# A change to a kernel

A Trainium2 kernel in raw Bass. Each change is traced through the code before it is run; then its result is given, and at the end why.

## The inputs

From the reference program:

~~~python
D_MODEL = 1024
BATCH = 1
SEQ = 256
DEPTH = 1
PLE_DIM = 256
DIFF_HEADS = 4
DIFF_HEAD_DIM = 64
DIFF_WIDTH = DIFF_HEADS * 2 * DIFF_HEAD_DIM
MOBA_HEADS = 8
MOBA_HEAD_DIM = 64
MOBA_WIDTH = MOBA_HEADS * MOBA_HEAD_DIM
MOBA_BLOCK = 256
MOBA_TOPK = 3
ROT_DIM = 16
ROPE_THETA = 500000.0
Q_CHUNK = 128
N_BRANCHES = 2
IN_COLS = 4 * DIFF_WIDTH + 4 * MOBA_WIDTH + N_BRANCHES * D_MODEL
EPS = 1e-6
SUBLN_EPS = 1e-5
D_MIX = D_MODEL
HEAD_DIM = 64
NSA_HEADS = 8
NSA_KV_HEADS = 2
NSA_WIDTH = NSA_HEADS * HEAD_DIM
KV_W = NSA_KV_HEADS * HEAD_DIM
CONV_GROUPS = 8
CONV_WIDTH = D_MIX - NSA_WIDTH
CONV_K = 3
CMP_BLK = 32
CMP_STRIDE = 16
SEL_BLK = 64
SEL_TOPN = 8
WINDOW = 512
Q_BLK = 64
FORCE_SCORE = 1e4
REL_BUCKETS = 32
REL_MAX_DIST = 128
PEER_HEADS = 8
PEER_NKEYS = 128
PEER_EXPERTS = PEER_NKEYS * PEER_NKEYS
PEER_QDIM = 128
PEER_TOPK = 16
PEER_CHUNK = 128
IN_COLS_2 = sum(IN_SIZES)
SPLIT_POINTS = tuple(int(v) for v in np.cumsum(IN_SIZES)[:-1])
def setup_inputs(seed=0):
    out = dict(first_inputs(seed))
    for name, value in second_inputs(seed + 1).items():
        if name != "x":
            out[name + "_2"] = value
    return out
def setup_inputs(seed=0):
    import zlib
    import numpy as np
    out = dict(_drawn_inputs(seed))
    spreads = {}
    factors = {'norm_g': 4.678,
     'lambda_k1': 6.171,
     'lambda_q2': 6.301,
     'lambda_k2': 2.765,
     'subln_g': 8.0,
     'ln_ffn_g_2': 4.019,
     'cmp_pe_k_2': 8.0,
     'cmp_pe_v_2': 3.416,
     'norm_attn_g_2': 4.507,
     'norm_conv_g_2': 4.831}
    for name, (base, spread) in spreads.items():
        noise = np.random.default_rng([zlib.crc32(name.encode()), seed]).standard_normal(out[name].shape)
        drawn = base * np.exp(spread * noise) if base else spread * noise
        out[name] = __import__('jax').numpy.asarray(drawn.astype(out[name].dtype))
    for name, factor in factors.items():
        out[name] = (out[name] * factor).astype(out[name].dtype)
    return out
~~~

## The kernel

This version passes the check below. Parts that the changes do not touch are left out, as marked.

~~~python
from contextlib import ExitStack
import numpy as np
import concourse.bass as bass
from concourse import mybir
F32 = mybir.dt.float32
F32R = mybir.dt.float32r
BF16 = mybir.dt.bfloat16
U32 = mybir.dt.uint32
ALU = mybir.AluOpType
ACT = mybir.ActivationFunctionType
AX = mybir.AxisListType.X
P = 128
T = 256
TT = T // P
D = 1024
KC = D // P
DH = 64
HEADS = 8
# ... lines 19 to 30 left out
TILE_STEPS = 12
SOFT_STEP = 2 * TILE_STEPS + 2
TOPK_STEPS = SOFT_STEP + 3
CMP_N, CMP_PAD = (T - 32) // 16 + 1, 32
RING = 4
HSLOT = D // 2
TRI = P + T
V_MODS = 4
MODS_A, MODS_O, MODS_B, MODS_C = 23, 26, 34, 40
OUT1_MODS = {1: 23, 3: 24, 5: 25}
FILL1 = [f"{n}{b}" for n, k in (("dg", 4), ("mg", 4), ("ga", 8), ("gb", 8)) for b in range(k)]
# ... lines 42 to 48 stand in the diff
    steps = [("norm", 0)]
    fill, mod = list(FILL1), list(range(2 * V_MODS, MODS_A))
    for n in FIRST1:
        steps += [("proj", n)] + {"dq1": [("small",)], "dq3": [("cact",)], "dk2": [("lam",)],
                                     "mk0": [("mod", 4)], "mk2": [("mod", 5)]}.get(n, [])
    fill = [("proj", n) for n in FILL1]
    steps += [("scores", 0), ("scores", 1), ("soft", 0), fill.pop(0), ("soft", 1), fill.pop(0)]
    for p in range(8):
        steps.append(("turn", p))
        if p + 2 < 8:
            steps.append(("scores", p + 2))
        steps += [fill.pop(0), ("mod", mod.pop(0))]
        if p + 2 < 8:
            steps.append(("soft", p + 2))
        if p < 7:
            steps += [fill.pop(0)] + [("subh", p - 5)] * (p >= 5) + [("pv", p)] + [("subln",)] * (p == 4)
            steps += [fill.pop(0)] + ([("subh", 2)] if p == 6 else []) + [("mod", mod.pop(0))]
        else:
# ... lines 67 to 100 stand in the diff
    assert not mod
    order = []
    for s in steps:
        k = {"proj": SLOTS_OF.get(s[-1], 1), "ple": 2, "merge": 8, "out1": 8, "gate": 8,
             "cmpk": 1, "cmpv": 1, "out2": 8, "wq": 8}.get(s[0], 0)
        order += [(s, i) for i in range(k)]
    return steps, order
STEPS, SLOTS = plan()
NSLOT = len(SLOTS)
SLOT_AT = {}
for _n, (_s, _i) in enumerate(SLOTS):
    SLOT_AT.setdefault(_s, _n)
SPLIT = {_n: _k for _k, _n in enumerate(n for n, (s, _) in enumerate(SLOTS) if s[0] not in ("ple", "cmpk", "cmpv"))}
NSPLIT = len(SPLIT)
SLOT_OF_SPLIT = {_k: _n for _n, _k in SPLIT.items()}
FILLERS = {("wq",): 15}
POOL_TILES = 48
LAST_MODS = [54 + 8 * i for i in range(8)]
QUADS = T // 4
COPY_LAG = 4
GRP = 16
# ... lines 122 to 133 left out
for _name, _w in (("ident", P), ("perm", P), ("cos", T), ("sin", T), ("mask", TRI), ("iota", P),
                  ("valid", TT), ("rev", TRI)):
# ... lines 136 to 138 left out
def block_program(nc, x_t, p_t, params, consts, weights, c_rows, mods, w2k, w2v, pe, keys, u_t, v_rows, final_rows,
                  bias_one, c_dram, bias_dram, g_dram, out_t):
    with ExitStack() as ctx:
# ... lines 142 to 146 left out
        arena = sb("arena", [P, P, T])
# ... lines 148 to 159 left out
        mod = sb("mod", [P, 48])
# ... lines 161 to 163 left out
        small = sb("small", [P, 64])
# ... lines 165 to 171 left out
        eps_c = sb("eps_c", [P, 3])
# ... lines 173 to 176 left out
        def flat(a, n):
            return arena[:, a:a + n, :].rearrange("p a b -> p (a b)")
        QK, RAW, DV, MV, SIL, SIG, OT = 0, 16, 32, 36, 40, 48, 64
        SC, PT, EX, SQ, MERGED, PLE, PTOK, TAB, MSK, REL = 72, 78, 88, 94, 102, 110, 118, 120, 122, 124
        SHEET, NQ, KS, KW, KCW, VCW, NV, CONV = 0, 16, 20, 21, 22, 25, 28, 30
# ... lines 182 to 198 left out
        sheet = flat(SHEET, 8).rearrange("p (h j) -> p h j", h=HEADS)
# ... lines 200 to 260 left out
        sheet_in = sem("sheet_in")
# ... lines 262 to 270 left out
        a_done = sem("a_done")
        a_read = sem("a_read")
# ... lines 273 to 288 left out
        x1_ready = sem("x1_ready")
# ... lines 290 to 310 left out
        turn_done = sem("turn_done")
# ... lines 312 to 364 left out
        for s in STEPS:
# ... lines 366 to 382 left out
            elif k in ("cmpk", "cmpv"):
                a_order += [s + (0,)]
            elif k in ("cmpk1", "cmpv1"):
# ... lines 386 to 392 left out
        AT = {s: n for n, s in enumerate(a_order)}
        rope_blocks = [n for n in FIRST1 if n[1] in "qk" and n[0] in "dm"]
        VT = {s: n for n, s in enumerate(v_order)}
        NA, NVB = len(a_order), len(v_order)
        squares_at, n = {}, 4
        for s in STEPS:
            if s[0] == "csq" or s[0] == "pv" and s[1] > 8:
                n += 1
                squares_at[("conv", s[1]) if s[0] == "csq" else ("attn", (s[1] - 9) // 2)] = n
        NORM_BASE = {0: 0, 2: 8, 3: 16}
        def filled(*s):
            return AT[s] + 1
        def part_of(kind, c):
            return {"merge": (blk(OT + c), (sub_gated, c + 1) if c < 4 else (o_ready, c - 3),
                              (a_done, filled("proj", "gb7"))),
                    "out1": (blk(MERGED + c), (merged_ready, c + 1), (v_done, VT["merge", 14 + c // 4] + 1)),
                    "gate": (xres[:, c, :], (v_read, VT["out1", c] + 1),
                             half_free[SPLIT[SLOT_AT["out1",]] + KC - 1, int(c >= 4)]),
                    "out2": (blk(OT + c), (o_ready, 4 + c + 1), (a_done, filled("proj", "cb3")))}[kind]
# ... lines 412 to 415 left out
            return 16 * (n // RING + 1) + (16 // RING) * more
        def freer(n):
            s, i = SLOTS[n]
            k = s[0]
            if k == "ple":
                return a_done, filled(*s, 4 * i + 3)
            return a_done, filled(*s, 0)
# ... lines 423 to 429 stand in the diff
        for k in range(NSPLIT):
            s, i = SLOTS[SLOT_OF_SPLIT[k]]
            if s[0] == "merge":
                half_free[k, 0] = v_done, VT[s + (2 * i,)] + 1
                half_free[k, 1] = v_done, VT[s + (2 * i + 1,)] + 1
                continue
            last = i == SLOTS_OF.get(s[-1], 1) - 1 or s[0] != "proj"
# ... lines 437 to 441 left out
            elif s[0] in ("wq", "gate"):
                half_free[k, 1] = a_done, filled(*s, i)
# ... lines 444 to 447 left out
            elif s[1] in ROWS:
                half_free[k, 1] = a_done, filled(*s, TT - 1)
            else:
                half_free[k, 1] = a_done, filled(*s)
        NHALF = n_half
        first_wq = SPLIT[SLOT_AT[("wq",)]]
        first_2 = SPLIT[SLOT_AT[("proj", "nq0")]]
# ... lines 455 to 469 stand in the diff
                return {0: -1, 2: first_2 + 1, 3: first_wq + 1}[s[1]]
            if s == ("mix", 0):
                return first_wq - KC + 1
            if s[0] == "proj":
                return SPLIT[SLOT_AT[s]] + (2 if s[1] in ("dq0", "nq0") else SLOTS_OF.get(s[1], 1))
            return -1
        def ahead_in(s, job):
            pair = s[0] in ("out2", "wq") and job == 0
            return min(SPLIT[SLOT_AT[s]] + job + 1 + pair, NSPLIT - 1)
        block = ctx.enter_context(nc.Block())
        @block.sync
        def _(sp):
            def load_slot(n):
                if n >= RING:
                    if n - RING in SPLIT:
                        k = SPLIT[n - RING]
# ... lines 486 to 504 left out
            first2 = SLOT_AT[("proj", "nq0")]
# ... lines 506 to 525 left out
            with sp.Fori(spill_from // RING, (spill_from + QUADS) // RING) as it:
                for s in range(RING):
                    n = it * RING + s
                    load_tile(u_t, NSLOT, s, n, ((lo1_done, NSPLIT + n - RING + 1),))
                    if s % 2:
                        sp.wait_ge(g_read, n - spill_from + 1)
                        at = (it * 2 + s // 2 - spill_from // 2) * (8 * GRP)
# ... lines 533 to 550 left out
        def _(pe_):
# ... lines 552 to 555 left out
            def take_a(n):
                nonlocal filled_a
                filled_a = n
                if n >= 2:
                    pe_.wait_ge(a_read, n - 1)
# ... lines 561 to 568 left out
            def fill_wait(count):
# ... lines 570 to 574 left out
                pe_.wait_ge(a_read, n - 1)
# ... lines 576 to 638 left out
            def rope_turn(b):
                pe_.wait_ge(small_in, 16 * 8)
                pe_.wait_ge(a_read, filled("proj", rope_blocks[b]))
                out = take_v(VT[("rope", rope_blocks[b])])
                mm(out, perm, blk(RAW + b), True, True).then_inc(v_done, 1)
            pending = []
            for s in STEPS:
                kind = s[0]
                fill_wait(FILLERS.get(s, 0))
                if kind == "small":
# ... lines 649 to 651 left out
                    mm(psum[0:HEADS, 6, 0:TRI], rel, rel_c[0:33, 0:TRI], True, True).then_inc(rel_done, 1)
# ... lines 653 to 667 left out
                elif kind == "proj" and s[1] in ROWS:
                    jobs, width, cols = ROWS[s[1]]
                    k0, slots = SPLIT[SLOT_AT[s]], SLOTS_OF.get(s[1], 1)
                    take, at, done = (take_v, VT, v_done) if jobs == 4 else (take_a, AT, a_done)
# ... lines 672 to 674 left out
                    for x in range(2 * slots):
                        half = half_ready(k0 + x // 2, x % 2)
                        for j in range(jobs):
                            if x == 0 and j == 2:
                                while pending:
                                    rope_turn(pending.pop(0))
                            if x == 0:
                                out[j] = take(at[s + (j,)])
# ... lines 683 to 695 left out
                elif kind == "proj":
                    base = 0 if s[1] in FIRST1 + FILL1 else 8
                    if s[1] in ("dq0", "nq0"):
                        split_pair(AT[s], SPLIT[SLOT_AT[s]], lambda c, base=base: pe_.wait_ge(h_ready, base + c + 1))
                    elif s[1] not in ("dq1", "nq1"):
                        split_projection(AT[s], SPLIT[SLOT_AT[s]], lambda c, base=base: pe_.wait_ge(h_ready, base + c + 1))
                    if s[1] in rope_blocks:
                        pending.append(rope_blocks.index(s[1]))
                        if len(pending) > 1:
                            rope_turn(pending.pop(0))
                elif kind == "gates":
                    pe_.wait_ge(a_read, filled("proj", "gt"))
# ... lines 708 to 711 left out
                elif kind == "scores":
                    p = s[1]
                    while pending:
                        rope_turn(pending.pop(0))
                    if p < 8:
                        pe_.wait_ge(rope_done, 16)
                        pe_.wait_ge(v_read, VT[("proj", "mv", 3)] + 1)
                        base = QK if p < 4 else QK + 8
# ... lines 720 to 726 stand in the diff
                        pe_.wait_ge(max_done, 4 * (p - 1))
                    out = scb(p)
                    for m in range(2):
                        r = slice(DH * m, DH * m + DH)
                        mm(out[:, m, 0:P], q[r, 0:P], k[r, 0:P], True, True)
                        last = mm(out[:, m, P:TRI], q[r, P:T], k[r, :], True, True)
                    last.then_inc(scores_done, 1)
                elif kind == "turn":
# ... lines 735 to 746 left out
                    last.then_inc(turn_done, 1)
                elif kind == "pv":
# ... lines 749 to 754 left out
                    if p < 4:
                        v = flat(DV, 4).rearrange("p (i n) -> p i n", i=TT)
                        mm(out, v[:, 0, P * p:P * p + P], pt[:, 0, 0:T], True, False)
                        last = mm(out[:, P:T], v[:, 1, P * p:P * p + P], pt[:, 0, T:TRI], False, True)
                    elif p < 8:
                        v = flat(MV, 4).rearrange("p (i n) -> p i n", i=TT)
                        for i in range(TT):
                            for m in range(2):
                                o, at = out[DH * m:DH * m + DH, P * i:T], P * (p - 4) + DH * m
                                last = mm(o, v[:, i, at:at + DH], pt[:, m, T * i:T + P * i], i == 0, i == 1)
                    else:
                        pe_.wait_ge(a_read, filled("proj", "nv", TT - 1))
                        v = flat(NV, 2).rearrange("p (i n) -> p i n", i=TT)
                        for m in range(2):
                            mm(out[DH * m:DH * m + DH, :], bd[:, m, (p - 8) // 2, :], cpt[:, m, :], True, False)
                        for w, pp in ((0, pt_of(p - 1)), (1, pt)):
                            for i in range(TT):
                                for m in range(2):
                                    o, at = out[DH * m:DH * m + DH, P * i:T], P * w + DH * m
                                    last = mm(o, v[:, i, at:at + DH], pp[:, m, T * i:T + P * i], False, w == 1 and i == 1)
                    last.then_inc(a_done, 1)
                elif kind == "subln":
                    for j in range(2):
                        pe_.wait_ge(osq_done, 2 * j + 2)
                        take_a(AT[s + (j,)])
                        mm(psum[:, AT[s + (j,)] % 2, :], ones[:, :], flat(SQ + 2 * j, 2), True, True).then_inc(a_done, 1)
# ... lines 781 to 785 left out
                elif kind == "merge":
                    pe_.wait_ge(max_done, 32)
                    for nb in range(KC):
                        k = SPLIT[SLOT_AT[s]] + nb
# ... lines 790 to 798 left out
                elif kind in ("out1", "out2"):
                    if kind == "out2":
                        split_pair(VT["out2", 0], first_wq - KC, part_ready("out2"), take_v, v_done, (1,))
                    for nb in range(2 if kind == "out2" else 0, KC):
                        split_projection(VT[s + (nb,)], SPLIT[SLOT_AT[s]] + nb, part_ready(kind), take_v, v_done)
                elif kind == "gate":
                    for nb in range(KC):
                        split_projection(AT[s + (nb,)], SPLIT[SLOT_AT[s]] + nb, part_ready(kind))
                elif kind == "cmpk":
                    pe_.wait_ge(a_read, filled("proj", "vc"))
                    pe_.wait_ge(cmp_in, 16 * 4)
                    w1s = [slot_ready(SLOT_AT[(n,)]) for n in ("cmpk", "cmpv")]
                    outs = [take_a(AT[n, 0]) for n in ("cmpk", "cmpv")]
# ... lines 812 to 818 left out
                elif kind in ("cmpk1", "cmpv1"):
                    s = (kind[:4],)
                    which = 0 if kind == "cmpk1" else 1
                    pe_.wait_ge(a_read, filled(*s, 0))
                    out = take_a(AT[s + (1,)])
                    if which == 0:
                        for g in range(2):
                            last = mm(out[DH * g:DH * g + DH, 0:CMP_PAD], w2s[0], h1[0][:, g, :], True, True)
                    else:
                        for r in range(4):
                            for g in range(2):
                                last = mm(out[32 * r:32 * r + 32, DH * g:DH * g + DH], h1[1][:, g, :], w2s[1],
# ... lines 831 to 837 stand in the diff
                    for i in range(TT):
                        for r in range(4):
                            for g in range(2):
                                at = (i * 4 + r) * CMP_PAD
                                last = mm(psum[:, 6 + g, at:at + CMP_PAD], blk(NQ + r)[DH * g:DH * g + DH, P * i:P * i + P],
                                          kct[DH * g:DH * g + DH, :], True, True)
                    last.then_inc(cmp_step, 1)
# ... lines 845 to 851 left out
                elif kind == "mix":
                    branch = ("conv", "attn")[s[1]]
# ... lines 854 to 857 left out
                elif kind == "wq":
                    split_pair(AT["wq", 0], first_wq, lambda c: pe_.wait_ge(h_ready, 16 + c + 1))
                    for nb in range(2, KC):
                        split_projection(AT[s + (nb,)], SPLIT[SLOT_AT[s]] + nb,
                                         lambda c: pe_.wait_ge(h_ready, 16 + c + 1))
                elif kind == "route":
                    pe_.wait_ge(peer_in, 16)
                    pe_.wait_ge(v_read, NVB)
                    for x in range(4):
                        i, first = x // 2, 4 * (x % 2)
                        if x >= 2:
                            pe_.wait_ge(key_read, x - 1)
                        for j in range(4):
                            for m in range(2):
                                hd = first + j
                                pe_.wait_ge(a_read, filled("wq", hd))
# ... lines 874 to 877 left out
            def u_tile(s, n, first):
# ... lines 879 to 896 left out
            pe_.wait_ge(a_read, NA)
# ... lines 898 to 901 left out
            for k in range(3):
                for i in range(TT):
                    at = ((k % 2) * TT + i) * P
# ... lines 905 to 986 left out
        def _(act):
            def empty(n, dst, func=ACT.Copy, cols=None, **kw):
                act.wait_ge(a_done, n + 1)
                src = abuf(n) if cols is None else abuf(n)[:, 0:cols]
                nc.scalar.activation(dst, src, func, **kw).then_inc(a_read, 1)
# ... lines 992 to 1012 left out
            def high_u(s, n, first):
                for b in range(2):
# ... lines 1015 to 1021 left out
                    at = b * HSLOT
# ... lines 1023 to 1029 left out
            def norm_square(k, c):
# ... lines 1031 to 1034 left out
                if k and c == 0:
                    act.wait_ge(a_done, filled(*{2: ("subln", 1), 3: ("mix", 1)}[k]))
# ... lines 1037 to 1046 left out
            for s in STEPS:
# ... lines 1048 to 1052 left out
                if kind in WIDE:
                    for j in range(KC):
# ... lines 1055 to 1057 left out
                        if kind == "merge" and j == 0:
                            nc.scalar.activation(blk(SIG + 8, 8), blk(SIG + 8, 8), ACT.Sigmoid).then_inc(gates_ready, 1)
# ... lines 1060 to 1066 left out
                if kind == "lam":
                    act.wait_ge(lam_step, 2)
                    nc.scalar.activation(small[:, 2:4], small[:, 0:2], ACT.Exp).then_inc(cact_ready, 1)
# ... lines 1070 to 1072 left out
                elif kind == "norm":
# ... lines 1074 to 1082 left out
                    if k == 2:
                        nc.scalar.activation(small[:, 56:58], eps_c[:, 0:2], ACT.Sqrt)
                        act.wait_ge(both_ssq, 1)
                        nc.scalar.activation(std[:, :], psum[:, 6, 0:T], ACT.Sqrt, scale=1.0 / D, bias=eps_c[:, 2:3])\
                            .then_inc(both_std, 1)
                    else:
                        empty(AT[s + ("ssq",)], std[:, :], ACT.Sqrt, scale=1.0 / D, bias=eps_c[:, 0:1])
# ... lines 1090 to 1096 left out
                    first = {0: 0, 2: 8, 3: 16}[k]
                    for c in range(KC):
                        act.wait_ge(t_ready, first + c + 1)
                        if c == 0 and k:
                            act.wait_ge(*((a_done, filled("gate", 7)) if k == 2 else (v_done, VT["out2", 7] + 1)))
                        t = blk(NTMP[k] + c)
                        if k:
                            sh = (0 if k == 2 else 24) + c
                            nc.scalar.activation(h_hi[:, c, :], t, ACT.Identity, bias=mod[:, sh:sh + 1]).then_inc(th_done, 1)
                        else:
                            nc.scalar.activation(h_hi[:, c, :], t, ACT.Copy).then_inc(th_done, 1)
                elif s == ("x1", 0):
                    act.wait_ge(x1_ssq, 1)
                    act.wait_ge(x_ready, KC)
                    nc.scalar.activation(blk(PLE), psum[:, 7, 0:T], ACT.Sqrt, scale=1.0 / D, bias=eps_c[:, 0:1])\
                        .then_inc(x1_std, 1)
                elif kind == "proj" and s[1] in ("dv", "mv"):
                    pass
                elif kind == "gates":
                    act.wait_ge(a_done, AT[s] + 1)
                    nc.scalar.activation(gsig[:, :, :], abuf(AT[s]).rearrange("p (i n) -> p i n", i=TT)[:, :, 0:24],
                                         ACT.Sigmoid).then_inc(a_read, 1)
# ... lines 1119 to 1125 stand in the diff
                    for g in range(2):
                        src = abuf(AT[s])[DH * g:DH * g + DH, :]
                        nc.scalar.activation(win[0:DH, g, :], src, ACT.Copy)
                        last = nc.scalar.activation(win[DH:P, g, 0:T - 1], src[:, 1:T], ACT.Copy)
                    last.then_inc(a_read, 1)
                elif kind == "proj":
# ... lines 1132 to 1137 stand in the diff
                elif kind == "soft":
                    p = s[1]
                    if p >= 2:
                        act.wait_ge(turn_done, p - 1)
                    for m in range(2):
                        for i in range(TT):
                            cols = slice(0, P) if i == 0 else slice(P, TRI)
# ... lines 1145 to 1149 left out
                    if p in (7, 15):
                        nc.scalar.activation(small[:, 58:60], eps_c[:, 0:2], ACT.Silu if p == 7 else ACT.Sqrt)
                elif kind == "turn":
                    p = s[1]
                    act.wait_ge(turn_done, p + 1)
                    if p >= 3:
                        act.wait_ge(a_done, filled("pv", p - 3) if p < 11 else filled("pv", (p - 3) | 1))
                    if p == 7:
                        nc.scalar.activation(small[:, 58:60], eps_c[:, 0:2], ACT.Sigmoid)
                    m = 1 if p < 4 else 2
                    nc.scalar.activation(pt_of(p)[:, 0:m, :], turned[:, 0:m, :], ACT.Copy).then_inc(pt_done, 1)
                elif kind == "pv":
                    p = s[1]
                    if p == 9:
                        act.wait_ge(mod_done, MODS_B)
                    empty(AT[s], blk(OT + (p if p < 8 else 4 + (p - 9) // 2)))
                    if p < 4:
                        act.wait_ge(a_read, filled("pv", p))
                        act.wait_ge(a_done, filled("norm", 0, "ssq"))
                        square(blk(OT + p), blk(SQ + p), osq_done)
                    if p > 8:
                        act.wait_ge(a_read, filled("pv", p))
                        act.wait_ge(x1_ssq, 1)
                        square(blk(OT + 4 + (p - 9) // 2), blk(SQ + 4 + (p - 9) // 2), osq_done)
                elif kind == "subln":
                    for j in range(2):
                        n = AT[s + (j,)]
                        act.wait_ge(a_done, n + 1)
                        nc.scalar.activation(flat(SQ + 2 * j, 2), psum[:, n % 2, :], ACT.Sqrt, scale=1.0 / P,
                                             bias=eps_c[:, 1:2]).then_inc(a_read, 1)
                    nc.scalar.activation(small[:, 56:58], eps_c[:, 0:2], ACT.Exp)
                elif kind == "ple":
                    act.wait_ge(mod_done, MODS_A)
# ... lines 1183 to 1190 left out
                elif kind in ("cmpk", "cmpv"):
# ... lines 1192 to 1198 left out
                    nc.scalar.activation(h1[which][:, :, 0:CMP_N], hid[:, 0:2, :], ACT.Gelu_apprx_tanh, bias=pebias[which]).then_inc(a_read, 1)
                elif kind in ("cmpk1", "cmpv1"):
# ... lines 1201 to 1203 left out
                    else:
# ... lines 1205 to 1210 left out
                        last.then_inc(a_read, 1)
# ... lines 1212 to 1214 left out
                elif kind == "csq":
                    b = s[1]
                    act.wait_ge(a_done, filled("gates"))
                    act.wait_ge(conv_done, b + 1)
                    square(blk(OT + b), blk(SQ + b), osq_done)
                elif kind == "cmps":
                    act.wait_ge(cmp_vec, 4)
                    nc.scalar.activation(flat(CSC, 2), flat(CSC, 2), ACT.Exp, scale=SCALE).then_inc(cmp_exp, 1)
# ... lines 1223 to 1229 left out
                elif kind == "route":
                    for n in range(2):
                        high_u(n, n, True)
                    for x in range(4):
                        i, first = x // 2, 4 * (x % 2)
# ... lines 1235 to 1274 left out
            first = POOL_TILES + COPY_LAG
# ... lines 1276 to 1294 left out
            def high_v(s, n, first, halves=(0, 1)):
                for b in halves:
# ... lines 1297 to 1303 left out
                    at = b * HSLOT
# ... lines 1305 to 1343 left out
            def row_square(k):
                act.wait_ge(x3_ready, k + 1)
                nc.scalar.activation(flat(28 + 2 * k, 2), x_rows[:, k // 2, half_of(k % 2)], ACT.Square,
                                     accum_out=small[:, 16 + k:17 + k]).then_inc(row_squared, 1)
            def row_root(i):
                act.wait_ge(row_ssq, i + 1)
                nc.scalar.activation(small[:, 22 + i:23 + i], small[:, 20 + i:21 + i], ACT.Sqrt, scale=1.0 / D,
                                     bias=eps_c[:, 0:1]).then_inc(row_std, 1)
# ... lines 1352 to 1358 left out
        def _(pool):
# ... lines 1360 to 1363 left out
            def load_mod(m):
                dst, b = mod_at(m)
                if m in (MODS_A, MODS_O, MODS_B):
                    pool.wait_ge(mod_done, m)
                elif not any(first <= m <= first + 3 for first in (0, MODS_A, MODS_O, MODS_B)):
                    pool.wait_ge(mod_done, m if m >= MODS_C else m - 3)
# ... lines 1370 to 1372 left out
            for s in STEPS:
                kind = s[0]
                if s == ("norm", 2):
                    pool.wait_ge(x_ready, KC)
                    pool.wait_ge(squared, 2 * KC - 1)
                    m = blk(MERGED + KC - 1)
# ... lines 1379 to 1387 left out
                    for j in range(KC):
                        while k_lo <= ahead_in(s, j):
                            src = ring[:, SLOT_OF_SPLIT[k_lo] % RING, HSLOT:D]
                            low(k_lo, (2 * k_lo + 1) % 4, src, 2 * k_lo + 2, lo1_done)
                            k_lo += 1
                elif kind == "mod":
                    m = s[1] + 3
# ... lines 1395 to 1414 stand in the diff
                    b = rope_blocks.index(s[1])
                    pool.wait_ge(small_in, 16 * 8)
                    pool.wait_ge(a_read, filled(*s))
                    nc.gpsimd.tensor_tensor(blk(QK + b), blk(RAW + b), cos_t, ALU.mult).then_inc(cos_done, 1)
                    if s[1] == "mq0":
                        pool.wait_ge(cact_ready, 2)
                        pool.dma_start(c_dram, c_act[0:1, :]).then_inc(cact_out, 16)
                    if s[1] in LOAD_AT:
                        load_mod(LOAD_AT.index(s[1]))
                    if s[1] == "dq2":
                        pool.wait_ge(rel_read, 1)
                        pool.dma_start(bias_one[0], bias_rows).then_inc(sheet_in, 16)
                elif kind == "soft" and s[1] >= 4:
# ... lines 1428 to 1432 left out
                    for m in range(2):
                        for i in range(TT):
                            cols = slice(0, P) if i == 0 else slice(P, TRI)
# ... lines 1436 to 1439 left out
                elif kind == "norm" and s[1] == 2:
                    nc.gpsimd.memset(blk(BD, 3), 0.0).then_inc(zero_set, 1)
                    for m in range(MODS_O, MODS_O + 2):
                        load_mod(m)
                elif s == ("proj", "mv"):
                    for m in range(2 * V_MODS, 2 * V_MODS + 3):
                        load_mod(m)
                elif kind == "ple":
# ... lines 1448 to 1453 stand in the diff
                elif kind == "z":
                    b = s[1]
                    pool.wait_ge(a_read, filled("proj", f"ch{b}"))
                    nc.gpsimd.tensor_tensor(blk(CONV + 4 + b), blk(CONV + 4 + b), blk(CONV + 8 + b), ALU.mult)\
                        .then_inc(z_done, 1)
                elif kind == "cgate":
                    b = s[1]
                    pool.wait_ge(conv_step, 3 * b + 3)
                    pool.wait_ge(a_read, filled("proj", f"cb{b}"))
                    pool.wait_ge(mod_done, MODS_B)
# ... lines 1464 to 1482 left out
            load_mod(MODS_C)
            for a in range(POOL_TILES, POOL_TILES + QUADS, 4):
                if a + 2 in LAST_MODS[1:]:
                    load_mod(MODS_C + LAST_MODS.index(a + 2))
# ... lines 1487 to 1501 left out
        def _(dve):
# ... lines 1503 to 1505 left out
            def inverse(std_value, ready):
                dve.wait_ge(a_read, std_value)
# ... lines 1508 to 1536 left out
            v.memset(eps_c[:, 1:2], SUBLN_EPS).then_inc(const_set, 1)
# ... lines 1538 to 1559 left out
            for s in STEPS:
# ... lines 1561 to 1567 left out
                if kind == "small":
                    dve.wait_ge(rel_done, 1)
                    v.tensor_scalar(bias_rows, psum[0:HEADS, 6, 0:TRI], 1.0 / SCALE, None, ALU.mult).then_inc(rel_read, 1)
                elif kind == "lam":
                    for j in range(2):
                        a, b = pcol("lam", 128 * j, 64), pcol("lam", 128 * j + 64, 64)
                        v.tensor_tensor_reduce(s_sb[:, 2048 + 64 * j:2112 + 64 * j], a, b, 1.0, 0.0, ALU.mult, ALU.add,
                                               small[:, j:j + 1]).then_inc(lam_step, 1)
                    dve.wait_ge(cact_ready, 2)
                    v.tensor_tensor(small[:, 4:5], small[:, 3:4], small[:, 2:3], ALU.subtract).then_inc(lam_step, 1)
                    dve.wait_ge(lam_step, 3)
                    v.tensor_scalar(small[:, 5:6], small[:, 4:5], -LAM_INIT, None, ALU.add).then_inc(lam_step, 1)
                    v.tensor_scalar(small[:, 6:7], pcol("subln_g"), 1.0 - LAM_INIT, None, ALU.mult).then_inc(lam_step, 1)
# ... lines 1581 to 1584 left out
                elif kind == "norm":
# ... lines 1586 to 1594 left out
                    if k == 2:
                        dve.wait_ge(h_ready, 8)
                        dve.wait_ge(x_ready, 8)
                        dve.wait_ge(a_done, filled("gate", KC - 1))
# ... lines 1599 to 1607 left out
                    first = {0: 0, 2: 8, 3: 16}[k]
                    for c in range(KC + 1):
# ... lines 1610 to 1615 left out
                        if c:
                            dve.wait_ge(th_done, first + c)
# ... lines 1618 to 1626 left out
                elif s == ("x1", 0):
                    dve.wait_ge(x1_std, 1)
                    v.reciprocal(blk(PLE + 1), blk(PLE)).then_inc(x1_rstd, 1)
                    dve.wait_ge(x1_rstd, 1)
                elif kind == "x1":
                    for c in (s[1] - 1,):
                        v.scalar_tensor_tensor(xres[:, c, :], blk(MERGED + c), pcol("final_g", c), blk(PLE + 1),
                                               ALU.mult, ALU.mult).then_inc(x1_ready, 1)
# ... lines 1635 to 1653 left out
                elif kind == "scores":
# ... lines 1655 to 1658 left out
                    if p == 0:
                        dve.wait_ge(sheet_in, 16)
                    if p == 8:
                        dve.wait_ge(sheet_in, 48)
# ... lines 1663 to 1669 left out
                elif kind == "soft":
# ... lines 1671 to 1677 left out
                    if p < 4:
                        e = ex_of(p)
                        v.tensor_scalar(rs[:, 2:4], rs[:, 2:4], small[:, 5:6], None, ALU.mult).then_inc(lam_scaled, 1)
# ... lines 1681 to 1691 left out
                    elif p >= 8:
                        j, br = (p - 8) // 2, 1 + p % 2
                        g = gsig[:, :, :].rearrange("p i (h b) -> p h i b", b=3)[:, j:j + 5:4, :, br]
                        dve.wait_ge(a_read, filled("gates"))
                        rr = rs.rearrange("p (m i) -> p m i", m=2)
                        v.tensor_tensor(rr, rr, g, ALU.mult).then_inc(gated_done, 1)
                elif kind == "pv" and 4 <= s[1] < 8:
                    for p in {6: (4, 5, 6), 7: (7,)}.get(s[1], ()):
                        dve.wait_ge(a_read, filled("pv", p))
                        dve.wait_ge(gates_ready, 4)
                        v.tensor_tensor(blk(OT + p), blk(OT + p), blk(SIL + p), ALU.mult).then_inc(o_ready, 1)
                elif kind == "subh":
                    hd = s[1]
                    dve.wait_ge(a_read, filled("subln", hd // 2))
# ... lines 1706 to 1738 left out
                elif kind == "gate":
# ... lines 1740 to 1745 left out
                    for nb in range(KC):
# ... lines 1747 to 1751 left out
                        dve.wait_ge(a_read, filled(*s, nb))
                        v.tensor_tensor(blk(PLE + nb), blk(PLE + nb), blk(SIG + nb), ALU.mult).then_inc(ple_step, 1)
                        dve.wait_ge(ple_step, nb + 1)
                        v.tensor_tensor(blk(MERGED + nb), xres[:, nb, :], blk(PLE + nb), ALU.add).then_inc(x_ready, 1)
                elif kind == "cmpk":
                    v.memset(flat(CBIAS, 2), NEG).then_inc(const_set, 1)
                    dve.wait_ge(const_set, 3)
                    dve.wait_ge(sheet_in, 48)
                    v.tensor_copy(cbias[:, 0, :, 0:CMP_N - 8], sheet[:, :, P + 31:T:16])
                    v.tensor_copy(cbias[:, 1, :, 0:CMP_N], sheet[:, :, 31:T:16]).then_inc(cmp_vec, 1)
                elif kind == "cmps":
# ... lines 1763 to 1780 left out
                    for i in range(TT):
                        g = gsig[:, i, :].rearrange("p (h b) -> p h b", b=3)[:, :, 0]
                        dve.wait_ge(a_read, filled("gates"))
# ... lines 1784 to 1848 left out
            for i in range(TT):
                dve.wait_ge(key_read, 2 * i + 2)
                at = TILE_STEPS * i
                mh = [(m, hd) for m in range(2) for hd in range(HEADS)]
                for _ in best16([scores_of(i)[:, m, hd, :] for m, hd in mh], [top_v[:, m, hd, :] for m, hd in mh],
                                [top_i[:, m, hd, :] for m, hd in mh]):
                    at += 1
                    dve.wait_ge(topk_step, at)
# ... lines 1857 to 1865 left out
                dve.wait_ge(topk_step, at)
                cands = s_sb[:, n * i:n * i + n].rearrange("p (h c) -> p h c", h=HEADS)
                for _ in best16([cands[:, hd, :] for hd in range(HEADS)], [best_v[:, i, hd, :] for hd in range(HEADS)],
                                [best_i[:, hd, :] for hd in range(HEADS)]):
                    at += 1
                    dve.wait_ge(topk_step, at)
                v.tensor_single_scalar(best_p[:, 0, :, :], best_i[:, :, :], 4, ALU.logical_shift_right)
                v.tensor_single_scalar(best_p[:, 1, :, :], best_i[:, :, :], 15, ALU.bitwise_and).then_inc(topk_step, 1)
                dve.wait_ge(topk_step, at + 1)
                v.tensor_copy(best_f, best_p[:, :, :, :]).then_inc(topk_step, 1)
                dve.wait_ge(topk_step, at + 2)
# ... lines 1877 to 1889 left out
                dve.wait_ge(topk_step, at + 3)
            at = 2 * TILE_STEPS
            best = best_v[:, :, :, :].rearrange("p i h k -> p (i h) k")
            v.tensor_copy(gsum[:, 0, :], best[:, :, 0]).then_inc(topk_step, 1)
            dve.wait_ge(topk_step, at + 1)
# ... lines 1895 to 1898 left out
            dve.wait_ge(topk_step, at + 3)
            v.reciprocal(gsum[:, 2, :], gsum[:, 1, :]).then_inc(topk_step, 1)
            dve.wait_ge(topk_step, at + 4)
# ... lines 1902 to 2007 left out
            def row_inverse(i):
                dve.wait_ge(row_std, i + 1)
                v.reciprocal(small[:, 24 + i:25 + i], small[:, 22 + i:23 + i]).then_inc(row_rstd, 1)
# ... lines 2011 to 2060 left out
def stream(x):
    w1, w2 = x["w_in"][0], x["w_in_2"][0]
    heads = [0, 4, 1, 5, 2, 6, 3, 7]
    at = np.cumsum([0, 512, 128, 128, 128, 128, 128, 128, 24, 512, 512, 512])
# ... lines 2065 to 2069 left out
    nq = w2[:, :512].reshape(D, 8, DH)[:, heads].reshape(D, 512)
# ... lines 2071 to 2099 left out
        elif k in ("cmpk", "cmpv"):
# ... lines 2101 to 2106 left out
def kernel(**inputs):
# ... lines 2108 to 2147 left out
    bias_dram = nc.dram_tensor("bias_rows", (P, HEADS, TRI), F32, kind="Internal").ap()
# ... lines 2149 to 2154 left out
~~~

## The check

Each version is built for the chip and then run in the instruction-level simulator with its race detector on. The run must end, and the outputs must be finite and agree with the reference within bounds. A version can fail by a data race, a semaphore race, a deadlock, NaN or inf, wrong values, a read of memory that it has not written, or a refusal by the build. The simulator fills memory that was never written with NaN and refuses most reads of bytes that still belong to an earlier tile. The race detector takes semaphore waits and drains, with what follows from them, as order. Queue order serves between TensorE's matmuls and transposes, except in the row-tile case below; on another engine it does not order a compute instruction's write after an earlier compute instruction's read, whatever the distance. It also counts as data races, when nothing orders them, two engines on one PSUM bank and 32-partition quadrant, reads included; two matmuls from different row tiles of one tiling mode into one bank and quadrant; and two Pool instructions in which different Q7 cores both read or both write the same 16 partitions, the cores being counted from each operand's start partition. A wait on an engine's compute instruction covers its earlier compute instructions. Most reads of SBUF or PSUM bytes last written under another tensor's name are refused, padding included.

## Change 1, to the kernel above

~~~diff
--- before.py
+++ after.py
@@ -42,7 +42,6 @@
 FILL2 = ["cc0", "ch0", "cc1", "ch1", "cb0", "cc2", "ch2", "cb1", "cc3", "ch3", "cb2", "cb3"]
 FIRST1 = [f"{n}{b}" for n in ("dq", "dk") for b in range(4)] + ["dv"] \
     + [f"{n}{b}" for n in ("mq", "mk") for b in range(4)] + ["mv"]
-FIRST2 = [f"nq{b}" for b in range(4)] + ["kc", "vc", "ks", "kw", "nv", "gt"]
 SLOTS_OF = {"dv": 4, "mv": 4, "nv": 2}
 ROWS = {"dv": (4, 512, T), "mv": (4, 512, T), "nv": (2, T, T)}
 def plan():
@@ -67,34 +66,37 @@
             steps += [("subh", 3), ("pv", p)]
     assert not fill
     assert not mod
-    mod = list(range(MODS_O, MODS_C))
+    side = [("mod", m) for m in range(MODS_O, MODS_B)] + [("x1", c) for c in range(1, 9)] \
+        + [("mod", m) for m in range(MODS_B, MODS_C)]
     steps += [("ple",), ("merge",), ("out1",), ("gate",)]
-    steps += [("norm", 2)]
-    for i, n in enumerate(FIRST2):
-        steps += [("proj", n)]
-        for k in {"nq0": (), "nq1": (0,), "nv": (7, 8), "gt": ()}.get(n, (i - 1,)):
-            steps += [("x1", k)] * (k < 9) + ([("mod", mod.pop(0))] if k else [])
+    steps += [("norm", 2), ("proj", "nq0"), ("proj", "nq1"), ("x1", 0)]
+    for step in ("gt", "ks", ("gates",), ("scores", 8), "kw", ("soft", 8), ("scores", 9), "kc", ("soft", 9), "vc",
+                 ("turn", 8), ("scores", 10), "nq2", ("cmpk",), ("cmpv",), ("soft", 10), "nq3", ("cmpk1",), ("cmpv1",),
+                 "nv", ("cmps",)):
+        steps += [step] if isinstance(step, tuple) else [("proj", step), side.pop(0)]
+        steps += [side.pop(0)] if step == "nv" else []
     fill = [("proj", n) for n in FILL2]
-    steps += [("scores", 8), ("gates",), ("scores", 9), ("soft", 8), fill.pop(0), ("soft", 9), ("cmpk",), ("cmpv",),
-              ("turn", 8), ("scores", 10), fill.pop(0), ("cmpk1",), ("cmpv1",), ("soft", 10), fill.pop(0), ("cmps",)]
     for p in range(9, 16):
-        steps += {10: [("z", 0), ("z", 1)], 12: [("z", 2)], 14: [("z", 3)]}.get(p, [])
+        steps += {10: [("z", 0)], 11: [("z", 1)], 13: [("z", 2)], 14: [("z", 3)]}.get(p, [])
         steps.append(("turn", p))
         if p + 2 < 16:
             steps.append(("scores", p + 2))
-        if p < 15:
-            steps.append(("mod", mod.pop(0)))
+        steps.append(side.pop(0))
         if p + 2 < 16:
             steps.append(("soft", p + 2))
-        steps += {10: [("conv", 0)], 11: [("cgate", 0), ("conv", 1)], 12: [("csq", 0)], 13: [("conv", 2), ("cgate", 1)],
-                  14: [("conv", 3), ("csq", 1)], 15: [("cgate", 2), ("csq", 2)]}.get(p, [])
+        steps += {10: [("conv", 0)], 11: [("conv", 1)], 12: [("cgate", 0)], 13: [("conv", 2), ("csq", 0), ("cgate", 1)],
+                  14: [("conv", 3), ("csq", 1)], 15: [("cgate", 2)]}.get(p, [])
+        if p == 14:
+            steps.append(side.pop(0))
         steps.append(fill.pop(0))
         if p == 9:
             steps.append(("cmpt",))
-        if p in (9, 12):
-            steps.append(fill.pop(0))
+        if p < 14:
+            steps += [side.pop(0), fill.pop(0)]
         if p in (9, 11, 13):
             steps.append(("pv", p))
+    assert not side
+    steps.append(("csq", 2))
     steps += [("cgate", 3), ("csq", 3), ("pv", 15), ("mix", 0)]
     assert not fill
     steps += [("mix", 1), ("out2",), ("norm", 3), ("wq",), ("route",)]
@@ -423,7 +425,9 @@
         def mod_at(m):
             if m >= MODS_C:
                 return flat(120, 4), 4
-            first, at = [x for x in ((0, MERGED), (MODS_A, RAW), (MODS_O, SIG + 8), (MODS_B, MERGED)) if x[0] <= m][-1]
+            if m >= MODS_B:
+                return flat((SIG + 8, SIG + 12, PLE + 2, PLE + 6)[(m - MODS_B) % 4], 4), (m - MODS_B) % 4
+            first, at = [x for x in ((0, MERGED), (MODS_A, RAW), (MODS_O, SIG + 8)) if x[0] <= m][-1]
             return flat(at + 4 * ((m - first) % 4), 4), (m - first) % 4
         half_free = {}
         n_half = 0
@@ -455,15 +459,11 @@
         AFTER = {"gate": first_2, "out2": first_wq}
         WIDE = ("merge", "out1", "gate", "out2", "wq")
         def ahead(s):
-            if s in (("soft", 8), ("soft", 9)):
-                return SPLIT[SLOT_AT[("proj", "cc0")]]
             if s[0] == "soft":
                 later = [x for x in STEPS[STEPS.index(s):] if x[0] == "proj"]
+                if s[1] in (8, 9, 10):
+                    return SPLIT[SLOT_AT[later[0]]]
                 return ahead(later[0]) if later else -1
-            if s == ("scores", 9):
-                return SPLIT[SLOT_AT[("proj", "cc0")]]
-            if s == ("proj", "gt"):
-                return SPLIT[SLOT_AT[("proj", "cc0")]]
             if s[0] == "norm" and s[1] == 0:
                 return 1
             if s[0] == "norm":
@@ -720,7 +720,7 @@
                         b = p % 4
                         q, k = blk(base + b), blk(base + 4 + b)
                     else:
-                        pe_.wait_ge(a_read, filled("proj", "kw"))
+                        pe_.wait_ge(a_read, max(filled("proj", f"nq{(p - 8) // 2}"), filled("proj", ("ks", "kw")[p % 2])))
                         pe_.wait_ge(v_read, VT["out1", KC - 1] + 1)
                         q, k = blk(NQ + (p - 8) // 2), blk(KS if p % 2 == 0 else KW)
                     if p >= 2:
@@ -831,7 +831,7 @@
                                           True, True)
                     last.then_inc(a_done, 1)
                 elif kind == "cmps":
-                    pe_.wait_ge(a_read, filled("cmpk", 1))
+                    pe_.wait_ge(a_read, max(filled("cmpk", 1), filled("proj", "nq3")))
                     pe_.wait_ge(pt_done, 9)
                     pe_.wait_ge(x1_std, 1)
                     pe_.wait_ge(both_std, 1)
@@ -1119,7 +1119,6 @@
                 elif kind == "proj" and s[1] == "nv":
                     for j in range(TT):
                         empty(AT[s + (j,)], blk(NV + j))
-                    nc.scalar.activation(small[:, 58:60], eps_c[:, 0:2], ACT.Sigmoid)
                 elif kind == "proj" and s[1] in ("kc", "vc"):
                     act.wait_ge(a_done, AT[s] + 1)
                     win = win_of(0 if s[1] == "kc" else 1)
@@ -1132,6 +1131,8 @@
                     if s[1] == "ga0":
                         act.wait_ge(rope_done, 16)
                     empty(AT[s], blk(dest[s[1]]))
+                    if s[1] == "gt":
+                        nc.scalar.activation(small[:, 58:60], eps_c[:, 0:2], ACT.Sigmoid)
                     if s[1] in ("gb2", "gb3", "gb4", "gb5"):
                         pair = blk(SIL + 2 * (int(s[1][2]) - 2), 2)
                         nc.scalar.activation(pair, pair, ACT.Silu).then_inc(gates_ready, 1)
@@ -1395,20 +1396,13 @@
                     if s[1] >= 2 * V_MODS and not any(first <= m < first + 3 for first in (MODS_A, MODS_O, MODS_B, MODS_C)):
                         load_mod(m)
                 elif s == ("gates",):
-                    pool.wait_ge(x1_ready, KC)
                     pool.wait_ge(t_ready, 2 * KC)
                     pool.wait_ge(squared, 2 * KC)
                 elif s == ("proj", "dg0"):
                     pool.wait_ge(sheet_in, 16)
                     pool.dma_start(bias_dram.rearrange("p h j -> p (h j)"),
                                    bias_one.rearrange("a h j -> a (h j)").to_broadcast([P, HEADS * TRI])).then_inc(sheet_in, 16)
-                elif s == ("proj", "vc"):
-                    pool.wait_ge(sheet_in, 32)
-                    pool.wait_ge(turn_done, 8)
-                    skew = bass.AP(bias_dram.tensor, bias_dram.offset + P - 1,
-                                   [[HEADS * TRI - 1, P], [TRI, HEADS], [1, T]])
-                    pool.dma_start(sheet, skew).then_inc(sheet_in, 16)
-                elif s == ("cmpk",):
+                elif s == ("x1", 1):
                     for m in range(MODS_B, MODS_B + 3):
                         load_mod(m)
                 elif kind == "proj" and s[1] in rope_blocks:
@@ -1448,6 +1442,11 @@
                     pool.wait_ge(rope_done, 16)
                     for m in range(MODS_A, MODS_O):
                         load_mod(m)
+                    pool.wait_ge(sheet_in, 32)
+                    pool.wait_ge(turn_done, 8)
+                    skew = bass.AP(bias_dram.tensor, bias_dram.offset + P - 1,
+                                   [[HEADS * TRI - 1, P], [TRI, HEADS], [1, T]])
+                    pool.dma_start(sheet, skew).then_inc(sheet_in, 16)
                 elif s == ("proj", "nq1"):
                     pool.wait_ge(h_ready, 16)
                     load_mod(MODS_O + 2)
~~~

### Trace

1. Hunks in order.
- FIRST2 is deleted, and `plan()` gets a new order for gt, ks, kw, kc, vc, nq2, nq3, nv, scores/soft 8 to 10, cmp steps, z/conv/cgate/csq, x1 and mod.
- `mod_at` sends mods 34 to 39 to blocks 56-59, 60-63, 112-115 and 116-119 instead of MERGED (102-117).
- `ahead` gets new limits for soft 8, 9 and 10.
- PE `scores` p>=8 waits on nq and ks/kw by name; `cmps` adds nq3.
- ACT moves the dummy Sigmoid into `small[:, 58:60]` from nv to gt.
- Pool drops `x1_ready` in gates, moves the skew DMA from vc to ple, and moves the first MODS_B loads from cmpk to ("x1", 1).

2. Do the lists empty? `side` holds 8 mods + 8 x1 + 6 mods = 22. Pops: eight strings (gt, ks, kw, kc, vc, nq2, nq3, nv), one more after nv, seven in the loop, one at p=14, five for p=9..13: 22. `fill` has 12: seven plus five. Both asserts hold.

3. Unrolled: gt mod26, ks mod27, gates, scores 8, kw mod28, soft 8, scores 9, kc mod29, soft 9, vc mod30, turn 8, scores 10, nq2 mod31, cmpk, cmpv, soft 10, nq3 mod32, cmpk1, cmpv1, nv mod33 x1_1, cmps. Then p=9: x1_2, cc0, cmpt, x1_3, ch0, pv 9; p=12: x1_8, cgate 0, ch2, mod34, cb1; p=13: mod35, mod36; p=14: mod37, mod38; p=15: mod39.

4. Is each conv input ready in order? z0 follows ch0, z1 (p=11) follows ch1 (p=10), z2 (p=13) follows ch2 (p=12), and z3 (p=14) follows ch3 (p=13). cgate 0 follows cb0 (p=11), cgate 1 follows cb1, cgate 2 follows cb2 and cgate 3 follows cb3. Each conv b precedes cgate b, and each csq b follows cgate b, so `conv_done, b + 1` can be met. `squares_at` is computed from STEPS: attn0 5, attn1 6, conv0 7, attn2 8, conv1 9, conv2 10, conv3 11, attn3 12. ACT issues squares in that order.

5. Scores. p=8 waits max(nq0, ks); p=9 nq0, kw; p=10 nq1, ks; p=12 nq2; p=14 nq3. All of these projections stand earlier in STEPS, nq3 before scores 14 by far. `a_read` rises in AT order, so the max covers both. Each scores also waits `v_read` of out1.

6. cmps now waits for max(cmpk 1, nq3). nq3 precedes cmpk1, so the larger value is cmpk 1. Banks 6 and 7 are covered by `pt_done` 9 (turn 8), `x1_std` and `both_std`; no turn lies between turn 8 and cmps. Turn 8's own waits are left out; soft 8 on ACT follows x1 0, as before.

7. The weight ring. Relative slots: nq0 0, nq1 1, gt 2, ks 3, kw 4, kc 5, vc 6, nq2 7, cmpk 8, cmpv 9, nq3 10, nv 11-12, cc0 13. nq0 and nq1 remain adjacent for `split_pair`; cmpk and cmpv are adjacent for the two `take_a` calls. At nq2, `ahead` is nq3: slot 10 needs slot 6 (vc) converted, which is done. At nv, `ahead` reaches cc0: slot 13 needs slot 9, freed by `a_done` of cmpv 0, which PE did earlier. Could a soft run too far ahead? soft 8 reaches kc, soft 9 reaches vc, soft 10 reaches nq3, each already allowed by the preceding proj (+1). soft 11 reaches ch0, whose split buffer was last used by nv slot 1, issued earlier on PE. No cycle.

8. Mod loads in the O group. norm 2 loads 26 and 27; nq1 loads 28 after `h_ready` 16. mod26 loads 29, no wait, slot 3 (68-71), behind the same `h_ready` wait. mod27 loads 30 after `mod_done` 27; mod30 loads 33 after 30; mods 31 to 33 would load 34 to 36 and are excluded. ACT pv 9 and Pool cgate wait `mod_done` MODS_B = 34 before touching OT.

9. Mod loads in the B group. ("x1", 1) follows mod33. load 34 waits `mod_done` 34, so blocks 56-63, last holding mods 30 and 31, are read. 35 and 36 follow behind that wait. mod34 loads 37 (116-119) without a wait of its own; mod35 loads 38 after 35, mod36 loads 39 after 36. Slot indices are still (m-34)%4, so per-slot counts do not change. Can Pool hang here? DVE reaches mod33 needing only earlier steps, and 33 was loaded at mod30.

10. Are 112-119 free? PLE+2..7 is last read by the DVE add that gives `x_ready`; Pool waits `x_ready` KC at norm 2. PTOK (118-119) was used in ple, whose PE work precedes gate, and `x_ready` follows the gate evacuation. PLE and PLE+1 (110, 111) hold x1's root and reciprocal until x1_8; the new slots start at 112.

11. x1_ready removal. It kept MERGED for x1 while MODS_B went to 102-117. Now mods no longer land in 102-109, so x1_8 at p=12 reads intact MERGED blocks. xres is written after DVE's wait on `a_done` of gate 7.

12. Skew DMA at ple. `sheet` is blocks 0-7. Before: dq2 gives `sheet_in` 16, dg0 gives 32; the wait 32 and the result 48 are unchanged. `turn_done` 8 covers score matmuls 0 to 7, the last readers of QK. turn 7 needs only earlier steps, so Pool does not close a cycle. Does the norm 2 scratch NTMP[2] lie in 0-7? Its value is left out; the `h_ready` 16 wait before loading mod 28 into 64-67 suggests OT, though it proves nothing. No printed line between ple and scores 8 writes 0-7.

13. ACT dummy Sigmoid at gt writes `small[:, 58:60]`, read by nobody printed. The gates Sigmoid and soft Exp get their tables from the build.

14. CBIAS, CSC, BD and the cpt buffers have addresses in left-out lines. Old MODS_B did not cover 56-63 or 118-119, so a hidden buffer there is the remaining risk. cmpk's memset of CBIAS now comes before mods 32 and 33; a block in 64-71 would matter too. Space remains elsewhere: 8-15 and 42-55 are named by no live constant at that time.

15. Tail: pt ring: turn 11 waits pv 9, turn 13 pv 11, turn 15 pv 13, each earlier in STEPS. Mods 26 to 39 are all done before mix 1, out2 and norm 3. `load_mod(MODS_C)` waits `mod_done` 40, met by mod39.

16. Weighing: no printed line gives a fault. The riskiest new access is the MODS_B loads into 56-63 and 112-119, closed by `pool.wait_ge(mod_done, m)` at m=34 and `pool.wait_ge(x_ready, KC)`. The early write of `sheet` comes second, closed by `pool.wait_ge(turn_done, 8)`. The forecast is a pass, with doubt left for the hidden block addresses.

Verdict before the run: it passes the check (chance of passing: 73 in 100).

### Result

The version passed the check. It also gave the right result on a Trainium2 chip.

## Why change 1 passed

A near version failed with a data race:

~~~text
RaceCondition: Single-core race (core 0)
WRITE(arena) without proper synchronization with prior op READ(arena) which is PE instruction #2231, but this WRITE is only synchronized with PE instructions through #2224.
Prior Instruction I-4065 :  PE Matmult out=[dt.float32@psum_set+3168:[[4096, 128], [1, 32]]] in=[dt.float32@arena_set+13056:[[32768, 64], [1, 32]], dt.float32@arena_set+4864:[[32768, 64], [1, 128]]] start_tensor_calc=True stop_tensor_calc=True tile_size=(64, 128) tile_position=(0, 0) 
[cut]
~~~

From that version to this one:

~~~diff
--- before.py
+++ after.py
@@ -72,6 +72,6 @@
     steps += [("norm", 2), ("proj", "nq0"), ("proj", "nq1"), ("x1", 0)]
     for step in ("gt", "ks", ("gates",), ("scores", 8), "kw", ("soft", 8), ("scores", 9), "kc", ("soft", 9), "vc",
-                 ("turn", 8), ("scores", 10), "nv", ("cmpk",), ("cmpv",), ("soft", 10), "nq2", ("cmpk1",), ("cmpv1",),
-                 "nq3", ("cmps",)):
+                 ("turn", 8), ("scores", 10), "nq2", ("cmpk",), ("cmpv",), ("soft", 10), "nq3", ("cmpk1",), ("cmpv1",),
+                 "nv", ("cmps",)):
         steps += [step] if isinstance(step, tuple) else [("proj", step), side.pop(0)]
         steps += [side.pop(0)] if step == "nv" else []
@@ -832,5 +832,5 @@
                     last.then_inc(a_done, 1)
                 elif kind == "cmps":
-                    pe_.wait_ge(a_read, filled("cmpk", 1))
+                    pe_.wait_ge(a_read, max(filled("cmpk", 1), filled("proj", "nq3")))
                     pe_.wait_ge(pt_done, 9)
                     pe_.wait_ge(x1_std, 1)
~~~

The easiest break is in `cmps`, where PE reads all four query blocks through `blk(NQ + r)`. The old order emptied all four before `cmpk`; the new plan leaves `nq2` before `cmpk` but puts `nq3` after `cmpv`, between the compression steps.

The near version put `nq3` directly before `cmps` and waited only for `filled("cmpk", 1)`. That count comes before the emptying of `nq3`. The message's read starts at arena element 4864 = 19 × 256, which is `NQ + 3`. Its output at 3168 = 6 × 512 + 96 is bank 6, `i` = 0, `r` = 3, `g` = 0: the seventh `cmps` matmul. #2231 is seven after #2224, which fits a write that had waited for the last `nq3` matmul. The message names no writer; it is likely ACT's `empty(AT[s], blk(dest[s[1]]))` for `nq3`. The other waits, `pt_done` 9, `x1_std` and `both_std`, do not cover it.

Here `nq3` stands before `cmpk1`, so `filled("cmpk", 1)` already exceeds `filled("proj", "nq3")`, and the `max` states both needs. The step order protects; the `max` keeps it protected if the order changes. The deciding rule is in the Trainium skill's architecture page: engines run in parallel and only semaphores order their accesses. The message applies it to this read. The near version on a chip: not run.

The trace in hindsight. The forecast was right. Step 6 decided it: `nq3` precedes `cmpk1`, so the wait value covers every query block; step 16 then ranked other accesses as riskier. Step 14 is false in "Space remains elsewhere: 8-15 and 42-55": the message's other operand starts at 13056 = 51 × 256 with 32 columns, which is `kct`, so block 51 is in use. Steps 12 and 14 rested on left-out addresses (`NTMP[2]`, `CBIAS`, `CSC`, `BD`). The pass shows no conflict there that the checker detects, and the correct chip run agrees.

To carry over. When producers are moved past other steps on a counting semaphore, recompute for each reader whether its awaited count still comes after every operand's evacuation, including readers that loop over several blocks such as `blk(NQ + r)`.
